# A change to a kernel

A Trainium2 kernel in raw Bass. Each change is traced through the code before it is run; then its result is given, and at the end why.

## The inputs

From the reference program:

~~~python
D_MODEL = 1024
BATCH = 1
SEQ = 512
DEPTH = 1
SSM_WIDTH = D_MODEL // 2
SSM_GROUP = 16
SSM_GROUPS = SSM_WIDTH // SSM_GROUP
SSM_STATE = 64
NSA_HEADS = 8
NSA_KV_GROUPS = 2
HEADS_PER_GROUP = NSA_HEADS // NSA_KV_GROUPS
HEAD_DIM = 64
NSA_WIDTH = NSA_HEADS * HEAD_DIM
CMP_STRIDE = 16
CMP_BLOCK = 2 * CMP_STRIDE
CMP_HIDDEN = 2 * HEAD_DIM
SEL_BLOCK = 64
SEL_TOP_K = 16
WINDOW = 512
Q_BLOCK = 128
D_FF = 4 * D_MODEL
N_MIXERS = 2
KV_WIDTH = 3 * 2 * NSA_KV_GROUPS * HEAD_DIM
IN_WIDTH = SSM_WIDTH + NSA_WIDTH + KV_WIDTH + 3 * NSA_HEADS + N_MIXERS * D_MODEL
EPS = 1e-6
NEG_INF = -1e30
FORCE_BONUS = 1e4
GRID_W = 64
CTX_LEN = 256
D_MIX = D_MODEL
ML_HEADS = 4
ML_HEAD_DIM = 128
ML_WIDTH = ML_HEADS * ML_HEAD_DIM
HG_HEADS = 4
HG_HEAD_DIM = 128
HG_WIDTH = HG_HEADS * HG_HEAD_DIM
ML_COLS = 4 * ML_WIDTH + 4 * ML_HEADS
HG_COLS = 5 * HG_WIDTH
IN_COLS = ML_COLS + HG_COLS
CONV_W = 3
D_FF_2 = 2816
ML_CHUNK = 64
HG_CHUNK = 32
N_MOD = 6
F32 = jnp.float32
def setup_inputs(seed=0):
    out = dict(first_inputs(seed))
    for name, value in second_inputs(seed + 1).items():
        if name != "x":
            out[name + "_2"] = value
    return out
def setup_inputs(seed=0):
    import zlib
    import numpy as np
    out = dict(_drawn_inputs(seed))
    spreads = {}
    factors = {'norm1_g': 6.871,
     'ssm_a_re': 200.0,
     'ssm_a_im': 67.976,
     'ssm_log_dt': 71.592,
     'ssm_b_re': 139.16,
     'ssm_b_im': 132.656,
     'ssm_c_re': 136.72,
     'ssm_c_im': 132.408,
     'ssm_b_glu': 62.05,
     'cmp_pe_k': 8.0,
     'cmp_pe_v': 2.999,
     'q_norm_g': 8.0,
     'k_norm_g': 8.0,
     'norm2_g': 3.147,
     'ctx_2': 5.391,
     'b_mod_2': 2.895,
     'norm1_w_2': 4.337,
     'mlstm_norm_w_2': 56.096,
     'hgrn_lb_logits_2': 24.356,
     'hgrn_norm_w_2': 4.666,
     'c_ctx_2': 4.317,
     'mlstm_conv_w_2': 5.318,
     'norm2_w_2': 8.0}
    for name, (base, spread) in spreads.items():
        noise = np.random.default_rng([zlib.crc32(name.encode()), seed]).standard_normal(out[name].shape)
        drawn = base * np.exp(spread * noise) if base else spread * noise
        out[name] = __import__('jax').numpy.asarray(drawn.astype(out[name].dtype))
    for name, factor in factors.items():
        out[name] = (out[name] * factor).astype(out[name].dtype)
    return out
~~~

## The kernel

This version passes the check below. Parts that the changes do not touch are left out, as marked.

~~~python
import concourse.bass as bass
from concourse import mybir
from contextlib import ExitStack
F32 = mybir.dt.float32
F32R = mybir.dt.float32r
U8 = mybir.dt.uint8
ACT = mybir.ActivationFunctionType
ALU = mybir.AluOpType
AX = mybir.AxisListType
ds = bass.ds
P = 128
T, C, D = 512, 256, 1024
S = C + T
TT, CT, DT = T // P, C // P, D // P
ST = CT + TT
EPS = 1e-6
GROUPS, GROUP, STATE = 32, 16, 64
STEP = P // GROUP
CHUNKS = T // STEP
UT = GROUPS * GROUP // P
# ... lines 21 to 26 left out
FT = FF // P
# ... lines 28 to 47 left out
TILES = (("params", 4), ("x", DT), ("u", UT), ("q", 4), ("kernel", 8), ("bt", 8), ("kv", 6), ("gates", 1),
         ("state", 4), ("v_tok", 2), ("qk_norm", 6), ("y", 4), ("o_nsa", 4), ("glu", UT), ("merge", 32),
         ("out1", DT), ("up1_0", FT // 2), ("down1_0", DT), ("up1_1", FT // 2), ("down1_1", DT),
         ("ctx", 4), ("gate_rows", 2), ("v2", 12), ("gate_cols", 1), ("hg_in", 16), ("hg", 64), ("ml", 32),
         ("out2", DT), ("up2_0", 24), ("down2_0", DT), ("up2_1", 20), ("down2_1", DT), ("final", 8))
CHUNK_OF = (("u", 2), ("q", 2), ("kv", 3), ("mod0", 8), ("cmp", 2), ("mod1", 8), ("mod2", 8), ("glu", 1),
            ("merge", 16), ("out1", 4),
            ("up1_0", 8), ("down1_0", 8), ("up1_1", 8), ("down1_1", 8), ("v2", 4), ("hg_in", 8), ("ml_in", 8),
            ("ml_o", 8), ("out2", 4), ("up2_0", 12), ("down2_0", 8), ("up2_1", 10), ("down2_1", 8))
def offsets(plan):
    at, out = 0, {}
# ... lines 59 to 62 left out
T0, C0 = offsets(TILES), offsets(CHUNK_OF)
BANKS, SLOTS = 4, 2
ARENA = 34 * 1024 - 160
(LOG_DT, DT_, AR_DT, ANGLE, TURNS, SIN_H, SIN, COS, MAG, MAG_STEP, DEN, NR, FR, FI, TMP, _1, _2, _3, _4) = range(19)
PR, PI = 20, 20 + STEP + 1
E1C, E1S, E8C, E8S = 38, 39, 40, 41
S5_TERMS = 44
TWO_PI = 6.283185307179586
TURN_A = 6.28125
TURN_B = 0.0019350051879882812
# ... lines 73 to 80 stand in the diff
SUMS = 2 * SEGS + 16
PRE_F, SUF_B, PRE_B, CTX_F = (2 * SEGS + k for k in (0, 4, 8, 10))
LEVELS = (64, 32, 16, 8, 4, 2, 1)
UNITS = 11
DIAG, PAIRS, HALVES, CONTEXT = 7, 8, 9, 10
ML_AFTER = 1, 3, 3
TINY = 1e-37
class Steps:
    def __init__(self, eng, sem):
        self.eng, self.sem, self.base, self.n = eng, sem, 0, 0
    def mark(self, ins):
        ins.then_inc(self.sem, 1)
        self.n += 1
        return self.base + self.n
    def wait(self, value):
        self.eng.wait_ge(self.sem, value)
# ... lines 97 to 104 left out
def two_block_program(nc, a, out):
    ctx = ExitStack()
    with ctx:
# ... lines 108 to 112 left out
        def sem(name):
            return ctx.enter_context(nc.semaphore(name))
# ... lines 115 to 135 left out
        hT_hi, = parts(hT_hi=(DT, T))
        hT = sb("hT", [P, DT, T])
        ring = sb("ring", [P, SLOTS, DT * 2 * P])
# ... lines 139 to 144 left out
        act_hi, act_lo, h_lo, w_hi, w_lo = parts(act_hi=(FT // 2, T), act_lo=(FT // 2, T), h_lo=(DT, T),
                                                 w_hi=(SLOTS, DT * 2 * P), w_lo=(SLOTS, DT * 2 * P))
        arena = sb("arena", [P, ARENA])
        def area(at, *shape):
            n = 1
            for k in shape:
                n *= k
            v = arena[:, at:at + n]
            names = "abcd"[:len(shape)]
            if len(shape) > 1:
                v = v.rearrange(f"p ({' '.join(names)}) -> p {' '.join(names)}",
                                **{k: s for k, s in zip(names[1:], shape[1:])})
            return v
        K = 1024
# ... lines 159 to 175 left out
        AT = 8 * K + GROUPS * (STEP + 1) * GROUP
# ... lines 177 to 192 left out
        y_ssm = area(8 * K, UT, T)
# ... lines 194 to 205 left out
        N = AT + 2 * K
        qn = area(N, 2, T)
        score = area(N + K, 2, 2, T)
        prob = area(N + 3 * K, 2, 2, T)
        probT = area(N + 5 * K, 2, 2, T)
        bias = area(N + 7 * K, 2, T)
        cscore = area(N + 8 * K, 2, NCMP)
        cprob = area(N + 8 * K + 64, 2, NCMP)
        cprobT = area(N + 8 * K + 128, 2, P)
        cbias = area(N + 8 * K + 384, 2, TT, NCMP)
        stats = area(N + 8 * K + 640, 2, 16)
        kcg = area(N + 8 * K + 672, NCMP)
# ... lines 218 to 226 stand in the diff
        relu2 = root
        ml_q = area(0, MH, T)
        hg_g = area(2 * K, MH, T)
        y_all = area(0, 2 * MH, T)
        ml_k = area(4 * K, MH, S)
        hg_q = area(7 * K, MH, T)
        hg_k = area(9 * K, MH, 2, S)
        sums = area(15 * K, MH, SUMS)
        at = 15 * K + MH * SUMS
# ... lines 236 to 240 left out
        ctx_tok = area(W2, CT, D)
# ... lines 242 to 253 left out
        at = W2 + CT * T + TT * T // 2 + 2 * TT * P
        y_tok = area(at, TT, P)
        squared = area(at + TT * P, TT, P)
        at = W2 + 6 * S
# ... lines 258 to 294 left out
        acc = banks[:BANKS]
# ... lines 296 to 301 left out
        loaded = [sem(f"chunk_loaded{i}") for i in range(SLOTS)]
        chunk_used = sem("chunk_used")
        acc_full = sem("acc_full")
        acc_out = [sem(f"acc_out{i}") for i in range(BANKS)]
        dve_step, act_step, pool_step = sem("dve_step"), sem("act_step"), sem("pool_step")
        consts = sem("consts")
        params, x_in, w_small = sem("params"), sem("x_in"), sem("w_small")
        sq_ready, sq_used = sem("sq_ready"), sem("sq_used")
        rstd_ready, h_ready = sem("rstd_ready"), sem("h_ready")
        s5_exp, s5_angle, s5_sin, s5_small, s5_bbar, pows_ready = (
            sem(n) for n in ("s5_exp", "s5_angle", "s5_sin", "s5_small", "s5_bbar", "pows_ready"))
        ca_ready, rot_ready, decay_ready = (sem(n) for n in ("ca_ready", "rot_ready", "decay_ready"))
        u_out, u_in, toep_zero, toep_in = (sem(n) for n in ("u_out", "u_in", "toep_zero", "toep_in"))
        e_swapped, z_scanned, z_swapped, xprev_ready = (sem(n) for n in ("e_swapped", "z_scanned", "z_swapped", "xprev_ready"))
        y_out, y_in, y_sum, gelu_done, yssm_ready = (sem(n) for n in ("y_out", "y_in", "y_sum", "gelu_done", "yssm_ready"))
        silu_ready, mod_full, mod_out, mod_in, mod_flipped, mod_ready = (
            sem(n) for n in ("silu_ready", "mod_full", "mod_out", "mod_in", "mod_flipped", "mod_ready"))
        mod_stored = [sem(f"mod_stored{k}") for k in range(2)]
        kv_in, blocks_ready = sem("kv_in"), sem("blocks_ready")
        hid_full, hid_ready, kc_full, kc_sq, kc_mean, kc_ready, vc_full, vc_ready = (
            sem(n) for n in ("hid_full", "hid_ready", "kc_full", "kc_sq", "kc_mean", "kc_ready", "vc_full", "vc_ready"))
        qk_sq, qk_rstd, k_normed, k_dup = (sem(n) for n in ("qk_sq", "qk_rstd", "k_normed", "k_dup"))
        qn_ready, score_full, cscore_full, score_ready, prob_ready, cprob_ready = (
            sem(n) for n in ("qn_ready", "score_full", "cscore_full", "score_ready", "prob_ready", "cprob_ready"))
# ... lines 326 to 331 stand in the diff
        ctx_in, h_scaled = sem("ctx_in"), sem("h_scaled")
        g16_ready, rows_in, neg_ready, ln_ready, rows_ready, max_out, cols_ready = (
            sem(n) for n in ("g16_ready", "rows_in", "neg_ready", "ln_ready", "rows_ready", "max_out", "cols_ready"))
        lb_logit, lb_sig, lb_ready, same_ready, ones_ready = (
            sem(n) for n in ("lb_logit", "lb_sig", "lb_ready", "same_ready", "ones_ready"))
        z_ctx, z_ready, f_ready, logf_ready, sums_ready, sums_kept = (
            sem(n) for n in ("z_ctx", "z_ready", "f_ready", "logf_ready", "sums_ready", "sums_kept"))
        diff_ready, exp_ready, kq_ready, hg_o, hg_rstd, hg_y, hg_flipped, hg_done = (
            sem(n) for n in ("diff_ready", "exp_ready", "kq_ready", "hg_o", "hg_rstd", "hg_y", "hg_flipped", "hg_done"))
        max_in, qk_conv, qk_ready, gap_ready, w_ready, p_ready, p_masked, ml_o, ml_h, ml_rstd, ml_y = (
            sem(n) for n in ("max_in", "qk_conv", "qk_ready", "gap_ready", "w_ready", "p_ready", "p_masked", "ml_o",
                             "ml_h", "ml_rstd", "ml_y"))
        conv_ready, silu2_ready, gated_ready, gated_hi_ready, act2_ready = (
            sem(n) for n in ("conv_ready", "silu2_ready", "gated_ready", "gated_hi_ready", "act2_ready"))
        keys_ready = sem("keys_ready")
        out_ready = sem("out_ready")
        def rows(at, name, src, tile=0):
# ... lines 349 to 383 left out
        def value(part):
            return part.bitcast(F32)
# ... lines 386 to 390 left out
        def full(eng, t, more=0):
            eng.wait_ge(acc_full, t + 1 + more)
        def copied(eng, t, more=0):
            eng.wait_ge(acc_out[t % BANKS], t // BANKS + 1 + more)
        def out_of(t, ins):
            ins.then_inc(acc_out[t % BANKS], 1)
        cells = iter(range(2, 24))
        def free(eng, place, n=1):
            cell = tick[:, next(cells)].unsqueeze(1)
            (eng.copy(cell, zero[:]) if eng is nc.scalar else eng.memset(cell, 0.0)).then_inc(place, n)
# ... lines 401 to 403 left out
        def _(sp):
            skipped = [0]
            def load(n, *pairs, i=0, per=0, split=None):
                if split is not None:
                    sp.wait_ge(split_ready, split + 1 + i * per)
                elif n >= SLOTS or per:
                    sp.wait_ge(chunk_used, n - SLOTS + 1 - skipped[0] + i * per)
                for dst, src in pairs:
                    sp.dma_start(dst, src).then_inc(loaded[n % SLOTS], 16)
            def columns(n, w, at, width, **kw):
                dst = ring[:, n % SLOTS, 0:DT * width].rearrange("p (k n) -> p k n", n=width)
                src = w[:, at:at + width] if isinstance(at, int) else w[:, ds(at, width)]
                src = src.rearrange("(k p) n -> p k n", p=P)
                half = DT // 2
                load(n, (dst[:, :half], src[:, :half]), (dst[:, half:], src[:, half:]), **kw)
            x_v = a["x"][0].rearrange("(t p) c -> p t c", p=P)
            for t in range(TT):
                sp.dma_start(x_tok[:, t], x_v[:, t]).then_inc(x_in, 16)
            w_in = a["w_in"][0]
            width = 2 * P
            for n in range(7):
                columns(n, w_in, n * width, width)
            def modulation(g):
                with sp.Fori(0, 4) as i:
                    for k in range(2):
                        columns(C0[f"mod{g}"] + k, a["w_mod_2"][0], i * (2 * width) + (8 * g + k) * width, width, i=i, per=2)
            modulation(0)
            for n in range(2):
                w1 = (a["cmp_wk1"], a["cmp_wv1"])[n][0].rearrange("(k p) n -> p k n", p=P)
                c = C0["cmp"] + n
                dst = ring[:, c % SLOTS, :].rearrange("p (k n) -> p k n", n=P)
                load(c, (dst[:, 0:8], w1[:, 0:8]), (dst[:, 8:16], w1[:, 8:16]))
            modulation(1)
            modulation(2)
            g = C0["glu"]
            w_glu = a["ssm_w_glu"][0].rearrange("(k p) n -> p k n", p=P)
# ... lines 440 to 463 stand in the diff
                with sp.Fori(0, 2) as i:
                    for k in range(4):
                        w = a["w_down"][0][h * FF // 2 + k % 2 * D:h * FF // 2 + (k % 2 + 1) * D, :]
                        columns(n + k, w, i * (2 * width) + k // 2 * width, width, i=i, per=4, split=q + k - 2)
            skipped[0] += SPLITS1 - 1
            w_in2 = a["w_in_2"][0]
            hg_at = mgate_at + 4 * MH
            for m, at in enumerate((hg_at + 3 * MH * P, 2 * MH * P)):
                for k in range(2):
                    n = C0["v2"] + 2 * m + k
                    dst = ring[:, n % SLOTS, :].rearrange("p (k n) -> p k n", k=DT // 2)
                    src = w_in2[k * D // 2:(k + 1) * D // 2, at:at + MH * P].rearrange("(k p) n -> p k n", p=P)
                    load(n, (dst[:, 0:2], src[:, 0:2]), (dst[:, 2:4], src[:, 2:4]),
                         split=SPLITS1 - SLOTS + k if m == 0 else None)
            def pairs(n, w, ats, i, per, split=None):
                dst = ring[:, n % SLOTS, :].rearrange("p (m k n) -> p m k n", m=2, k=DT)
                load(n, *[(dst[:, m], w[:, ds(at, P)].rearrange("(k p) n -> p k n", p=P)) for m, at in enumerate(ats)],
                     i=i, per=per, split=split)
            with sp.Fori(0, MH) as i:
                for k, (m0, m1) in enumerate(((0, 1), (2, 4))):
# ... lines 484 to 487 left out
            with sp.Fori(0, MH) as i:
                for k in range(2):
                    n = C0["ml_o"] + k
                    dst = ring[:, n % SLOTS, 0:DT // 2 * P].rearrange("p (k n) -> p k n", n=P)
# ... lines 492 to 494 left out
            for h, width2 in enumerate(F2_HALF):
# ... lines 496 to 508 left out
                with sp.Fori(0, 2) as i:
                    for k in range(4):
                        dst = ring[:, (n + k) % SLOTS, 0:width2 * P].rearrange("p (k n) -> p k n", n=P)
                        src = a["w_down_2"][0][rows2, ds(i * (4 * P) + k * P, P)].rearrange("(k p) n -> p k n", p=P)
                        half = width2 // 2
                        load(n + k, (dst[:, :half], src[:, :half]), (dst[:, half:], src[:, half:]), i=i, per=4,
                             split=q + k - 2)
            out_v = out[0].rearrange("(t p) c -> p t c", p=P)
            for t in range(TT):
                for k in range(2):
                    copied(sp, T0["final"] + 2 * t + k)
                sp.dma_start(out_v[:, t], out_tok[:, t]).then_inc(stored, 16)
            sp.wait_ge(stored, 16 * TT)
        @block.gpsimd
        def _(pool):
# ... lines 524 to 527 left out
            pool.memset(mean_d[:], 1.0 / D).then_inc(consts, 1)
# ... lines 529 to 593 left out
            pool.wait_ge(merged_ready, 2)
# ... lines 595 to 616 left out
            with pool.Fori(0, MH) as i:
                pool.wait_ge(sums_kept, i + 2)
                for u, m in enumerate(LEVELS):
                    full(pool, unit_tiles(u - 2)[0] if u >= 2 else unit_tiles(CONTEXT - u)[1] - 16, 16 * i)
                    def split(x):
# ... lines 622 to 651 left out
            def low(n, q, more=0):
                pool.wait_ge(hi_ready, q + 1 + more)
                pool.tensor_tensor(w_lo[:, n % SLOTS, :], ring[:, n % SLOTS, :], value(w_hi[:, n % SLOTS, :]), ALU.subtract)\
                    .then_inc(split_ready, 1)
            for k in range(2):
                low(C0["up2_0"] + k, SPLITS1 + k)
            for h, width2 in enumerate(F2_HALF):
# ... lines 659 to 663 left out
                def gated_low(i, j):
                    pool.wait_ge(gated_hi_ready, done + 2 * i + j + 1)
                    pool.tensor_tensor(act_lo[:, ds(2 * i + j, 1), :], gated[:, j].unsqueeze(1),
                                       value(act_hi[:, ds(2 * i + j, 1), :]), ALU.subtract).then_inc(act2_ready, 1)
# ... lines 668 to 694 left out
        def _(pe):
            def claim(t, more=0):
                if t >= BANKS:
                    pe.wait_ge(acc_out[t % BANKS], t // BANKS + more)
            def arrived(n, more=0):
                pe.wait_ge(loaded[n % SLOTS], 32 * (n // SLOTS + 1) + 32 * more)
# ... lines 701 to 704 left out
            def mean_square(ready, used, n):
                for k in range(DT):
                    pe.wait_ge(sq_ready, ready + k + 1)
                    pe.matmul(stat[:, 0:n], mean_d[:], sq[:, k % 2, 0:n], start=k == 0, stop=k == DT - 1)\
                      .then_inc(sq_used, 1)
            def linear(t, n, src, tiles=2, kt=DT, i=0, tile_rounds=0, slot_rounds=0, wait=None):
                arrived(n, i * slot_rounds)
                w = slot(n, kt)
                for m in range(tiles):
                    claim(t + m, i * tile_rounds)
                    for k in range(kt):
                        if wait is not None and m == 0:
                            pe.wait_ge(h_ready, wait + k + 1)
                        ins = pe.matmul(acc[(t + m) % BANKS][:], w[:, k, m * P:(m + 1) * P], src[:, k, :],
                                        start=k == 0, stop=k == kt - 1)
                        if m == 0 and k == 0 and n:
                            ins.then_inc(chunk_used, 1)
                    ins.then_inc(acc_full, 1)
# ... lines 723 to 729 left out
            ins.then_inc(acc_full, 1)
            for m in range(4):
                ins = flip(acc[1][:, 99 * m:99 * (m + 1)], frows[0:99, m, :], 99)
            ins.then_inc(acc_full, 1)
            for k in range(2):
                for m in range(UT):
                    ins = flip(acc[2 + k][:, m * P:(m + 1) * P], cn[:, k, m, :])
                ins.then_inc(acc_full, 1)
            pe.wait_ge(x_in, 16 * TT)
            for c in range(DT):
# ... lines 740 to 743 left out
                ins.then_inc(acc_full, 1)
            mean_square(0, 0, T)
            def projections(name, chunks, start):
                for n in range(chunks):
                    linear(T0[name] + 2 * n, C0[name] + n, hT, wait=start if n == 0 else None)
# ... lines 749 to 751 left out
            for m in range(8):
# ... lines 753 to 757 left out
                ins.then_inc(acc_full, 1)
            pe.wait_ge(pows_ready, 1)
            for m in range(8):
# ... lines 761 to 765 left out
                ins.then_inc(acc_full, 1)
# ... lines 767 to 774 left out
            ins.then_inc(acc_full, 1)
# ... lines 776 to 778 left out
            for m in range(4):
# ... lines 780 to 786 left out
                ins.then_inc(acc_full, 1)
            pe.wait_ge(silu_ready, 2)
            def modulation(g):
                with pe.Fori(0, 4) as i:
                    for k in range(2):
# ... lines 792 to 795 left out
                        for kt in range(DT):
                            ins = pe.matmul(mod_banks[k][0:2, 0:2 * P], silu_c[:, kt, :], w[:, kt, :],
                                            start=kt == 0, stop=kt == DT - 1)
                            if kt == 0:
                                ins.then_inc(chunk_used, 1)
                        ins.then_inc(mod_full, 1)
            modulation(0)
            for kind in range(2):
# ... lines 804 to 806 left out
                for k in range(CMP_BLOCK // 2):
# ... lines 808 to 810 left out
                    if k == 0:
                        ins.then_inc(chunk_used, 1)
                ins.then_inc(hid_full, 1)
            for m in range(2):
# ... lines 815 to 819 left out
                ins.then_inc(acc_full, 1)
            modulation(1)
            for m in range(6):
# ... lines 823 to 825 left out
                pe.matmul(acc[t % BANKS][:], mean_hd[:], sq[:, m % 2, :], start=True, stop=True).then_inc(acc_full, 1)
# ... lines 827 to 839 left out
            for m in range(4):
# ... lines 841 to 847 left out
                ins.then_inc(acc_full, 1)
# ... lines 849 to 893 left out
            for c in range(4):
                t = T0["o_nsa"] + c
                claim(t)
                for m in range(TT):
                    ins = flip(acc[t % BANKS][:, m * P:(m + 1) * P], o_tok[:, m, c * P:(c + 1) * P])
                ins.then_inc(acc_full, 1)
            pe.wait_ge(gelu_done, UT)
            linear(T0["glu"], C0["glu"], gelu_y, tiles=UT, kt=UT)
# ... lines 902 to 927 stand in the diff
                        ins = pe.matmul(out, u[:, n % SLOTS, cols], v[:, k, :],
                                        start=start and k == w[0][0] and m == 0, stop=stop and k == w[-1][0] and m == 2)
# ... lines 930 to 947 stand in the diff
                    for c in range(4):
                        pe.wait_ge(split_ready, q + c + 1 + 4 * i)
                        for m in range(2):
                            b = t + c // 2 * 2 + m
                            if c % 2 == 0:
                                claim(b, i)
                            w = [(k + c % 2 * DT, slice((2 * k + m) * P, (2 * k + m + 1) * P)) for k in range(DT)]
                            ins = product(acc[b % BANKS][:], w, (act_hi, act_lo), n + c, i, m == 0, c % 2 == 0, c % 2 == 1)
                            if c % 2:
                                ins.then_inc(acc_full, 1)
# ... lines 958 to 960 left out
            for c in range(4):
                t = T0["ctx"] + c
                claim(t)
# ... lines 964 to 967 left out
                ins.then_inc(acc_full, 1)
# ... lines 969 to 972 left out
            pe.wait_ge(h_ready, 4 * DT)
            for m, src in enumerate((hT, hcT)):
# ... lines 975 to 979 left out
                ins.then_inc(acc_full, 1)
            for m in range(2):
                n = C0["v2"] + 2 * m
                arrived(n)
                for b in range(ST):
                    t = T0["v2"] + ST * m + b
                    claim(t)
                    for k in range(DT):
# ... lines 988 to 992 left out
                        if (b, k) in ((0, 0), (ST - 1, DT // 2)):
                            ins.then_inc(chunk_used, 1)
                    ins.then_inc(acc_full, 1)
# ... lines 996 to 1005 left out
            ins.then_inc(acc_full, 1)
            with pe.Fori(0, MH) as i:
                t = T0["hg_in"]
                for c in range(2):
# ... lines 1010 to 1012 left out
                    for m in range(2):
                        b = t + 2 * c + m
                        claim(b, i)
                        for k in range(DT):
                            ins = pe.matmul(acc[b % BANKS][:], w[:, m, k, :], hT[:, k, :], start=k == 0, stop=k == DT - 1)
                            if m == 0 and k == 0:
                                ins.then_inc(chunk_used, 1)
                        ins.then_inc(acc_full, 1)
# ... lines 1021 to 1029 left out
            with pe.Fori(0, MH) as i:
                def ml_project(m):
# ... lines 1032 to 1038 left out
                    for k in range(DT):
                        ins = pe.matmul(acc[b % BANKS][:, 0:cols], w[:, k, :], src[:, k, :],
                                        start=k == 0, stop=k == DT - 1)
                        if m < 2 and k == 0:
                            ins.then_inc(chunk_used, 1)
                    ins.then_inc(acc_full, 1)
                for u in range(UNITS):
# ... lines 1046 to 1051 left out
                    for s in range(TT):
# ... lines 1053 to 1057 left out
                        elif u == HALVES:
# ... lines 1059 to 1061 left out
                            if s % 2:
                                ins.then_inc(acc_full, 1)
                        else:
# ... lines 1065 to 1067 left out
                            if d:
                                ins.then_inc(acc_full, 1)
                    if u <= PAIRS:
                        ins.then_inc(acc_full, 1)
# ... lines 1072 to 1098 left out
            with pe.Fori(0, MH) as i:
                t = T0["ml"]
                pe.wait_ge(keys_ready, i + 1)
                for s in range(ST):
                    b = t + s
                    claim(b, 2 * i)
                    pe.matmul(acc[b % BANKS][:], keys[:, s * P:(s + 1) * P], qc[:, ds(i, 1), :].rearrange("p o n -> p (o n)"),
                              start=True, stop=True).then_inc(acc_full, 1)
# ... lines 1107 to 1120 left out
                for c in range(2):
# ... lines 1122 to 1124 left out
                    for k in range(DT // 2):
                        ins = pe.matmul(acc[(t + 6) % BANKS][:], w[:, k, :], hT[:, c * DT // 2 + k, :],
                                        start=c == 0 and k == 0, stop=c == 1 and k == DT // 2 - 1)
                        if k == 0:
                            ins.then_inc(chunk_used, 1)
                ins.then_inc(acc_full, 1)
# ... lines 1131 to 1134 left out
                ins.then_inc(acc_full, 1)
# ... lines 1136 to 1139 left out
            pe.wait_ge(h_ready, 5 * DT)
            for h, width2 in enumerate(F2_HALF):
                n, q, t = C0[f"up2_{h}"], SPLIT0[f"up2_{h}"], T0[f"up2_{h}"]
                with pe.Fori(0, width2 // 2) as i:
                    for c in range(2):
                        pe.wait_ge(split_ready, q + c + 1 + 2 * i)
                        for m in range(2):
# ... lines 1147 to 1149 left out
                            product(acc[b % BANKS][:], w, (hT_hi, h_lo), n + c, i, m == 0, True, True).then_inc(acc_full, 1)
# ... lines 1151 to 1153 left out
                def down(c, i, rows, counts):
                    ins = product(acc[(t + c) % BANKS][:], rows, (act_hi, act_lo), n + c, i, counts,
                                  rows[0] == w[0], rows[-1] == w[-1])
                    if rows[-1] == w[-1]:
                        ins.then_inc(acc_full, 1)
                def chunk(c, i):
                    pe.wait_ge(split_ready, q + c + 1 + 4 * i)
# ... lines 1161 to 1178 left out
            for t in range(TT):
                for k in range(2):
# ... lines 1181 to 1184 left out
                    ins.then_inc(acc_full, 1)
        @block.scalar
        def _(sc):
# ... lines 1188 to 1196 left out
            for dst, src in param_loads:
                sc.dma_start(dst, src).then_inc(params, 16)
            for dst, src in small_loads:
                sc.dma_start(dst, src).then_inc(w_small, 16)
# ... lines 1201 to 1256 left out
            def modulation(g):
                with sc.Fori(0, 4) as i:
                    for k in range(2):
# ... lines 1260 to 1262 left out
                        sc.copy(mod_rows[:, k], mod_banks[k][0:2, 0:2 * P]).then_inc(mod_out, 1)
# ... lines 1264 to 1299 left out
            sc.copy(vc[0:NCMP].rearrange("p g n -> p (g n)"), banks[6][0:NCMP, 0:P]).then_inc(vc_ready, 1)
# ... lines 1301 to 1309 left out
            with sc.Fori(0, KVG) as gi:
# ... lines 1311 to 1322 left out
                for n in range(QUERIES):
# ... lines 1324 to 1328 left out
                        sc.wait_ge(o_full, gi * QUERIES + n - 1)
                    sc.copy(cprobT[0:NCMP, n % 2, :], banks[3][0:NCMP, 0:P])
                    sc.copy(probT[:, n % 2, 1, 0:w], banks[6][:, 0:w]).then_inc(pt_out, 1)
                sc.wait_ge(o_full, gi * QUERIES + QUERIES)
            for k in range(2):
                sc.wait_ge(mod_stored[k], 16 + 16 * 12)
            for m in range(UT):
# ... lines 1336 to 1364 stand in the diff
            inverse_root(rstd[:], stat[:]).then_inc(rstd_ready, 1)
# ... lines 1366 to 1372 stand in the diff
                    for k in range(4):
                        full(sc, t + k, 4 * i)
                        sc.wait_ge(act_ready, 4 * i + FT // 2 * h + k + 1)
                        out_of(t + k, sc.activation(relu[:, k % 2, :], acc[(t + k) % BANKS][:], ACT.Relu))
                        copied(sc, t + k, i)
                        sc.activation(act_hi[:, ds(4 * i + k, 1), :], relu[:, k % 2, :].unsqueeze(1), ACT.Square)\
                          .then_inc(act_hi_ready, 1)
                        if k % 2:
                            high(n + 2 + k // 2, q + 2 + k // 2, 2 * i, i, free=True)
                n, q = C0[f"down1_{h}"], SPLIT0[f"down1_{h}"]
                if h == 0:
                    with sc.Fori(0, 2) as i:
                        for k in range(2, 6):
                            high(n + k, q + k, 4 * i, 2 * i)
                else:
                    for k in range(2, 8):
                        high(n + k, q + k)
            sc.wait_ge(lb_logit, 1)
            sc.activation(lb[:, 0], lb[:, 2], ACT.Sigmoid, scale=-1.0).then_inc(lb_sig, 1)
            sc.activation(lb[:, 1], lb[:, 2], ACT.Sigmoid).then_inc(lb_sig, 1)
# ... lines 1393 to 1405 left out
            def shifted(dst, shift, col, scaled):
                for c in range(DT):
                    sc.wait_ge(h_scaled, scaled + c + 1)
                    sc.activation(dst[:, c, :], dst[:, c, :], ACT.Identity, bias=mod[:, shift * DT + c, col:col + 1])\
                      .then_inc(h_ready, 1)
# ... lines 1411 to 1434 left out
            sc.copy(gcol.rearrange("p d b h -> p (d b h)"), acc[t % BANKS][:, 0:n]).then_inc(cols_ready, 1)
# ... lines 1436 to 1441 left out
            with sc.Fori(0, MH) as i:
# ... lines 1443 to 1465 left out
                sc.copy(sums[:, ds(i, 1), :], sums1.unsqueeze(1)).then_inc(sums_kept, 1)
            sc.wait_ge(sums_kept, MH + 1)
            with sc.Fori(0, MH) as i:
# ... lines 1469 to 1476 left out
                def decay(dst, x, bias=None, sign=1):
                    dst = dst.rearrange("p (a n) -> p a n", n=P) if len(dst.shape) == 2 else dst
# ... lines 1479 to 1517 left out
                for u in range(2, DIAG):
                    exps(u)
                    for m in range(3):
                        if ML_AFTER[m] == u - 1:
                            b = ml_tile(m)
                            full(sc, b, 16 * i)
                            dst = (ml_q[:, ds(i, 1), :], ml_k[:, ds(i, 1), C:], ml_k[:, ds(i, 1), 0:C])[m]
# ... lines 1525 to 1635 left out
        def _(ve):
            step = Steps(ve, dve_step)
            def product(out, x, y):
                return ve.tensor_tensor(out, x, y, ALU.mult)
# ... lines 1640 to 1724 left out
            ve.tensor_tensor(vbar, t0, t1, ALU.subtract).then_inc(s5_bbar, 1)
# ... lines 1726 to 1802 left out
            ve.tensor_tensor(xprev[:, :, 1:], xprev[:, :, 1:], z1[:, :, 0:n], ALU.subtract).then_inc(xprev_ready, 1)
# ... lines 1804 to 1887 left out
                    ve.wait_ge(pt_full, gi * QUERIES + n + 1)
                    ve.tensor_copy(probT[:, n % 2, 0, 0:w], banks[5][:, 0:w]).then_inc(cpt_out, 1)
                combine(QUERIES - 1, weighed)
                step.leave(KVG)
            ve.wait_ge(y_in, 32)
            for m in range(UT):
# ... lines 1894 to 1914 stand in the diff
                        t = T0[name] + k
                        full(ve, t, 4 * i)
                        x = xT[:, ds(4 * i + k, 1), :].rearrange("p a n -> p (a n)")
                        if gain is None:
                            out_of(t, ve.tensor_tensor(x, acc[t % BANKS][:], x, ALU.add))
                        else:
                            out_of(t, ve.scalar_tensor_tensor(x, acc[t % BANKS][:], mod[:, ds(gain * DT + k + 4 * i, 1), 0],
                                                              x, ALU.mult, ALU.add))
            def residual_done(name):
# ... lines 1924 to 1937 stand in the diff
                  .then_inc(h_new_ready, 1)
# ... lines 1939 to 1945 stand in the diff
                with ve.Fori(0, 4) as i:
                    step.enter(i, 4)
                    for k in range(4):
                        copied(ve, t + k, i)
                        step(product(relu2[:, k % 2, :], relu[:, k % 2, :], relu[:, k % 2, :]))
                        ve.wait_ge(act_hi_ready, FT // 2 * h + 4 * i + k + 1)
                        ve.tensor_tensor(act_lo[:, ds(4 * i + k, 1), :], relu2[:, k % 2, :].unsqueeze(1),
                                         value(act_hi[:, ds(4 * i + k, 1), :]), ALU.subtract).then_inc(act_ready, 1)
                        if k % 2:
                            low(n + 2 + k // 2, q + 2 + k // 2, 2 * i)
                    step.leave(4)
                n, q, t = C0[f"down1_{h}"], SPLIT0[f"down1_{h}"], T0[f"down1_{h}"]
                def round_(i, splits):
                    for m in range(2):
                        for k in range(2 * m, 2 * m + 2):
                            if k + 2 < splits:
                                low(n + 2 + k, q + 2 + k, 4 * i)
# ... lines 1963 to 1980 left out
            ve.tensor_tensor(lb[:, 2], logits[:, :, 1], logits[:, :, 0], ALU.subtract).then_inc(lb_logit, 1)
# ... lines 1982 to 2045 left out
            def convolve(chains, done):
                rounds = []
                for chain, (out, src, rows_, col, first) in enumerate(chains):
                    taps = [4] + [k for k in range(TAPS) if k != 4 and (rows_ > 1 or k // 3 == 1)]
                    for n, k in enumerate(taps[1 - first:]):
# ... lines 2051 to 2053 left out
                        ys, xs = slice(max(0, -dy), rows_ - max(0, dy)), slice(max(0, -dx), w - max(0, dx))
# ... lines 2055 to 2237 left out
~~~

## The check

Each version is built for the chip and then run in the instruction-level simulator with its race detector on. The run must end, and the outputs must be finite and agree with the reference within bounds. A version can fail by a data race, a semaphore race, a deadlock, NaN or inf, wrong values, a read of memory that it has not written, or a refusal by the build. The simulator fills memory that was never written with NaN and refuses most reads of bytes that still belong to an earlier tile.

## Change 1, to the kernel above

~~~diff
--- before.py
+++ after.py
@@ -73,8 +73,8 @@
 TURN_C = TWO_PI - TURN_A - TURN_B
 ROUND = 12582912.0
 ATT_STEPS = 136
-SPLITS1 = 32
-SPLIT0 = {name: C0[name] - C0["up1_0"] for name in ("up1_0", "down1_0", "up1_1", "down1_1")}
+SPLITS1 = C0["v2"] - C0["merge"]
+SPLIT0 = {name: C0[name] - C0["merge"] for name in ("merge", "out1", "up1_0", "down1_0", "up1_1", "down1_1")}
 SPLIT0.update((name, C0[name] - C0["up2_0"] + SPLITS1) for name in ("up2_0", "down2_0", "up2_1", "down2_1"))
 F2_HALF = (12, 10)
 SEGS = (P + 1) * ST
@@ -218,9 +218,13 @@
         kkg = area(N + 9 * K, 2, T)
         o_tok = area(6 * K, TT, HEADS * HD)
         y_nsa = area(4 * K, 4, T)
-        merged = area(N, DT, T)
-        sig = area(N + 4 * K, 2, T)
-        prod = area(N + 5 * K, 2, 2, T)
+        merged = area(0, DT, T)
+        sig = area(12 * K, 2, T)
+        prod = area(28 * K, 2, T)
+        mix_hi, mix_lo = h_lo, hT_hi
+        ssm_hi, ssm_lo = act_lo[:, 10:10 + UT], act_lo[:, 0:UT]
+        nsa_hi, nsa_lo = act_lo[:, 4:8], act_hi[:, 8:12]
+        merged_hi, merged_lo = h_lo, act_hi[:, 0:DT]
         h_new = area(8 * K, DT, T)
         assert FT * T + DT * T + 2 * SLOTS * DT * 2 * P == 28 * K
         relu = area(28 * K, 2, T)
@@ -326,6 +330,8 @@
         pt_full, pt_out, cpt_out, o_full, o_ready = (sem(n) for n in ("pt_full", "pt_out", "cpt_out", "o_full", "o_ready"))
         merged_ready, x1_ready, act_hi_ready, act_ready = (
             sem(n) for n in ("merged_ready", "x1_ready", "act_hi_ready", "act_ready"))
+        mix_hi_ready, mix_ready, nsa_hi_ready, merged_hi_ready, merged_parts = (
+            sem(n) for n in ("mix_hi_ready", "mix_ready", "nsa_hi_ready", "merged_hi_ready", "merged_parts"))
         h_new_ready, h_hi_ready = sem("h_new_ready"), sem("h_hi_ready")
         hi_ready, split_ready, split_used = sem("hi_ready"), sem("split_ready"), sem("split_used")
         stored = sem("stored")
@@ -440,24 +446,28 @@
             dst = ring[:, g % SLOTS, :].rearrange("p (k n) -> p k n", k=UT)
             load(g, (dst[:, 0:2], w_glu[:, 0:2]), (dst[:, 2:4], w_glu[:, 2:4]))
             gates_at = gate_at + 3 * HEADS
-            with sp.Fori(0, DT) as i:
-                for m, w in enumerate((a["w_proj_ssm"], a["w_proj_nsa"])):
-                    n = C0["merge"] + m
-                    dst = ring[:, n % SLOTS, 0:12 * P].rearrange("p (k n) -> p k n", n=P)
-                    load(n, (dst[:, 0:DT], w_in[:, ds(i * P + gates_at + m * D, P)].rearrange("(k p) n -> p k n", p=P)),
-                         (dst[:, DT:], w[0][:, ds(i * P, P)].rearrange("(k p) n -> p k n", p=P)), i=i, per=2)
-            def whole(name, w, chunks):
+            def mixer(m, i, split=None):
+                n = C0["merge"] + m
+                dst = ring[:, n % SLOTS, 0:12 * P].rearrange("p (k n) -> p k n", n=P)
+                load(n, (dst[:, 0:DT], w_in[:, ds(i * P + gates_at + m * D, P)].rearrange("(k p) n -> p k n", p=P)),
+                     (dst[:, DT:], (a["w_proj_ssm"], a["w_proj_nsa"])[m][0][:, ds(i * P, P)].rearrange("(k p) n -> p k n", p=P)),
+                     i=i, per=2, split=split)
+            with sp.Fori(0, 1) as i:
+                for m in range(2):
+                    mixer(m, i)
+            with sp.Fori(1, DT) as i:
+                for m in range(2):
+                    mixer(m, i, split=m - 2)
+            def whole(name, w, chunks, split=None):
                 with sp.Fori(0, chunks // 2) as i:
                     for k in range(2):
-                        columns(C0[name] + k, w, i * (2 * width) + k * width, width, i=i, per=2)
-            whole("out1", a["w_out"][0], 4)
+                        columns(C0[name] + k, w, i * (2 * width) + k * width, width, i=i, per=2,
+                                split=None if split is None else split + k - 2)
+            whole("out1", a["w_out"][0], 4, SPLIT0["out1"])
             for h in range(2):
                 n, q = C0[f"up1_{h}"], SPLIT0[f"up1_{h}"]
                 w = a["w_up"][0][:, h * FF // 2:(h + 1) * FF // 2]
-                if h == 0:
-                    for k in range(2):
-                        columns(n + k, w, k * width, width)
-                with sp.Fori(1 - h, 4) as i:
+                with sp.Fori(0, 4) as i:
                     for k in range(2):
                         columns(n + k, w, i * (2 * width) + k * width, width, i=i, per=2, split=q + k - 2)
                 n, q = C0[f"down1_{h}"], SPLIT0[f"down1_{h}"]
@@ -902,26 +912,6 @@
             pe.wait_ge(yssm_ready, UT)
             for c in range(4):
                 copied(pe, T0["o_nsa"] + c)
-            with pe.Fori(0, DT) as i:
-                for m in range(2):
-                    n = C0["merge"] + m
-                    arrived(n, i)
-                    w = ring[:, n % SLOTS, 0:12 * P].rearrange("p (k n) -> p k n", n=P)
-                    for j, (at, kt, src) in enumerate(((0, DT, hT), (DT, 4, (y_ssm, y_nsa)[m]))):
-                        t = T0["merge"] + 2 * m + j
-                        claim(t, i)
-                        for k in range(kt):
-                            ins = pe.matmul(acc[t % BANKS][:], w[:, at + k, :], src[:, k, :], start=k == 0, stop=k == kt - 1)
-                            if j == 0 and k == 0:
-                                ins.then_inc(chunk_used, 1)
-                        ins.then_inc(acc_full, 1)
-            def looped(name, src, rounds):
-                with pe.Fori(0, rounds) as i:
-                    for k in range(2):
-                        linear(T0[name] + 2 * k, C0[name] + k, src, i=i, tile_rounds=1, slot_rounds=1)
-            pe.wait_ge(merged_ready, DT + 1)
-            looped("out1", merged, 2)
-            mean_square(DT + 6, DT, T)
             def product(out, w, x, n, more, q, start, stop):
                 for k, cols in w:
                     for m, (u, v) in enumerate(((w_hi, x[0]), (w_hi, x[1]), (w_lo, x[0]))):
@@ -930,18 +920,38 @@
                         if q and k == w[0][0] and m == 0:
                             ins.then_inc(split_used, 1)
                 return ins
-            for h in range(2):
-                n, q, t = C0[f"up1_{h}"], SPLIT0[f"up1_{h}"], T0[f"up1_{h}"]
-                with pe.Fori(0, 4) as i:
+            pe.wait_ge(mix_ready, 1 + UT)
+            with pe.Fori(0, DT) as i:
+                for m in range(2):
+                    n = C0["merge"] + m
+                    pe.wait_ge(split_ready, m + 1 + 2 * i)
+                    ys = ((ssm_hi, ssm_lo), (nsa_hi, nsa_lo))[m]
+                    for j, (at, kt, x) in enumerate(((0, DT, (mix_hi, mix_lo)), (DT, 4, ys))):
+                        t = T0["merge"] + 2 * m + j
+                        claim(t, i)
+                        w = [(k, slice((at + k) * P, (at + k + 1) * P)) for k in range(kt)]
+                        product(acc[t % BANKS][:], w, x, n, i, j == 0, True, True).then_inc(acc_full, 1)
+            def wide(name, x, rounds):
+                n, q, t = C0[name], SPLIT0[name], T0[name]
+                with pe.Fori(0, rounds) as i:
                     for c in range(2):
                         pe.wait_ge(split_ready, q + c + 1 + 2 * i)
                         for m in range(2):
                             b = t + 2 * c + m
                             claim(b, i)
-                            if h == 0 and c == 0 and m == 0:
-                                pe.wait_ge(h_ready, 2 * DT)
                             w = [(k, slice((2 * k + m) * P, (2 * k + m + 1) * P)) for k in range(DT)]
-                            product(acc[b % BANKS][:], w, (hT_hi, h_lo), n + c, i, m == 0, True, True).then_inc(acc_full, 1)
+                            product(acc[b % BANKS][:], w, x, n + c, i, m == 0, True, True).then_inc(acc_full, 1)
+            pe.wait_ge(merged_parts, DT)
+            wide("out1", (merged_hi, merged_lo), 2)
+            mean_square(DT + 6, DT, T)
+            def looped(name, src, rounds):
+                with pe.Fori(0, rounds) as i:
+                    for k in range(2):
+                        linear(T0[name] + 2 * k, C0[name] + k, src, i=i, tile_rounds=1, slot_rounds=1)
+            for h in range(2):
+                if h == 0:
+                    pe.wait_ge(h_ready, 2 * DT)
+                wide(f"up1_{h}", (hT_hi, h_lo), 4)
                 n, q, t = C0[f"down1_{h}"], SPLIT0[f"down1_{h}"], T0[f"down1_{h}"]
                 pe.wait_ge(act_ready, 2 + (h + 1) * FT // 2)
                 with pe.Fori(0, 2) as i:
@@ -1336,29 +1346,40 @@
                 sc.wait_ge(y_sum, m + 1)
                 sc.activation(gelu_y[:, m, :].rearrange("p (j s) -> p s j", s=STEP), yT[:, m], ACT.Gelu_apprx_tanh)\
                   .then_inc(gelu_done, 1)
+            sc.copy(mix_hi[:], hT[:]).then_inc(mix_hi_ready, 1)
             for c in range(4):
                 t = T0["o_nsa"] + c
                 full(sc, t)
-                out_of(t, sc.copy(y_nsa[:, c, :], acc[t % BANKS][:]))
+                sc.copy(nsa_hi[:, c, :], acc[t % BANKS][:]).then_inc(nsa_hi_ready, 1)
             sc.wait_ge(gelu_done, UT)
             for m in range(UT):
                 t = T0["glu"] + m
                 full(sc, t)
                 out_of(t, sc.activation(yT[:, m].rearrange("p s j -> p (s j)"), acc[t % BANKS][:], ACT.Sigmoid,
                                         bias=vcol("ssm_b_glu", m)))
-            with sc.Fori(0, DT) as i:
-                sc.wait_ge(merged_ready, i + 1)
-                for m in range(2):
-                    t = T0["merge"] + 2 * m
-                    full(sc, t, 4 * i)
-                    out_of(t, sc.activation(sig[:, m, :], acc[t % BANKS][:], ACT.Sigmoid))
             def high(n, q, more=0, slots=0, free=False):
                 sc.wait_ge(loaded[n % SLOTS], 32 * (n // SLOTS + 1) + 32 * slots)
                 if not free:
                     sc.wait_ge(split_used, q + more)
                 sc.copy(w_hi[:, n % SLOTS, :], ring[:, n % SLOTS, :]).then_inc(hi_ready, 1)
+            n = C0["merge"]
+            high(n, 0, free=True)
+            for m in range(UT):
+                sc.wait_ge(yssm_ready, m + 1)
+                sc.copy(ssm_hi[:, m, :], y_ssm[:, m, :]).then_inc(mix_hi_ready, 1)
+            with sc.Fori(0, DT) as i:
+                for m in range(2):
+                    high(n + 1 + m, 1 + m, 2 * i, i)
+                    t = T0["merge"] + 2 * m
+                    full(sc, t, 4 * i)
+                    sc.wait_ge(merged_ready, i + 1)
+                    out_of(t, sc.activation(sig[:, m, :], acc[t % BANKS][:], ACT.Sigmoid))
             sc.wait_ge(merged_ready, DT + 1)
-            high(C0["up1_0"], 0, free=True)
+            for c in range(DT):
+                sc.copy(merged_hi[:, c, :], merged[:, c, :]).then_inc(merged_hi_ready, 1)
+            for k in range(1, 4):
+                high(C0["out1"] + k, SPLIT0["out1"] + k)
+            high(C0["up1_0"], SPLIT0["up1_0"])
             sc.wait_ge(x1_ready, 1)
             squares(xT, T, DT)
             sc.wait_ge(sq_used, 2 * DT)
@@ -1366,7 +1387,7 @@
             for c in range(DT):
                 sc.wait_ge(h_new_ready, c + 1)
                 sc.copy(hT_hi[:, c, :], h_new[:, c, :]).then_inc(h_hi_ready, 1)
-            high(C0["up1_0"] + 1, 1, free=True)
+            high(C0["up1_0"] + 1, SPLIT0["up1_0"] + 1, free=True)
             for h in range(2):
                 n, q, t = C0[f"up1_{h}"], SPLIT0[f"up1_{h}"], T0[f"up1_{h}"]
                 with sc.Fori(0, 4) as i:
@@ -1894,21 +1915,44 @@
                 y = yT[:, m].rearrange("p s j -> p (s j)")
                 ve.scalar_tensor_tensor(y, y_us[:, m].rearrange("p s j -> p (s j)"), vcol("ssm_d", m), y, ALU.mult, ALU.add)\
                   .then_inc(y_sum, 1)
+            ve.wait_ge(mix_hi_ready, 1)
+            ve.tensor_tensor(mix_lo[:], hT[:], value(mix_hi[:]), ALU.subtract).then_inc(mix_ready, 1)
+            for c in range(4):
+                t = T0["o_nsa"] + c
+                ve.wait_ge(nsa_hi_ready, c + 1)
+                out_of(t, ve.tensor_tensor(nsa_lo[:, c, :], acc[t % BANKS][:], value(nsa_hi[:, c, :]), ALU.subtract))
             for m in range(UT):
                 copied(ve, T0["glu"] + m)
                 product(y_ssm[:, m, :], gelu_y[:, m, :], yT[:, m].rearrange("p s j -> p (s j)")).then_inc(yssm_ready, 1)
+            for m in range(UT):
+                ve.wait_ge(mix_hi_ready, m + 2)
+                ve.tensor_tensor(ssm_lo[:, m, :], y_ssm[:, m, :], value(ssm_hi[:, m, :]), ALU.subtract).then_inc(mix_ready, 1)
+            def low(n, q, more=0):
+                ve.wait_ge(hi_ready, q + 1 + more)
+                ve.tensor_tensor(w_lo[:, n % SLOTS, :], ring[:, n % SLOTS, :], value(w_hi[:, n % SLOTS, :]), ALU.subtract)\
+                  .then_inc(split_ready, 1)
+            free(ve, chunk_used)
             free(ve, merged_ready)
+            n = C0["merge"]
+            low(n, 0)
             with ve.Fori(0, DT) as i:
-                ve.wait_ge(merged_ready, i + 1)
                 for m in range(2):
+                    low(n + 1 + m, 1 + m, 2 * i)
                     t = T0["merge"] + 2 * m + 1
                     copied(ve, t - 1, i)
                     full(ve, t, 4 * i)
-                    out_of(t, product(prod[:, 0, m, :], sig[:, m, :], acc[t % BANKS][:]))
+                    ve.wait_ge(merged_ready, i + 1)
+                    out_of(t, product(prod[:, m, :], sig[:, m, :], acc[t % BANKS][:]))
                 for m in range(2):
                     copied(ve, T0["merge"] + 2 * m + 1, i)
-                ve.tensor_tensor(merged[:, ds(i, 1), :], prod[:, 0, 0:1, :], prod[:, 0, 1:2, :], ALU.add)\
+                ve.tensor_tensor(merged[:, ds(i, 1), :], prod[:, 0:1, :], prod[:, 1:2, :], ALU.add)\
                   .then_inc(merged_ready, 1)
+            for c in range(DT):
+                ve.wait_ge(merged_hi_ready, c + 1)
+                ve.tensor_tensor(merged_lo[:, c, :], merged[:, c, :], value(merged_hi[:, c, :]), ALU.subtract)\
+                  .then_inc(merged_parts, 1)
+            for k in range(1, 4):
+                low(C0["out1"] + k, SPLIT0["out1"] + k)
             def residual(name, rounds, gain=None):
                 with ve.Fori(0, rounds) as i:
                     for k in range(4):
@@ -1924,14 +1968,9 @@
                 for k in range(BANKS):
                     copied(ve, T0[name] + DT - BANKS + k)
                 ve.memset(tick[:, 1:2], 0.0).then_inc(x1_ready, 1)
-            def low(n, q, more=0):
-                ve.wait_ge(hi_ready, q + 1 + more)
-                ve.tensor_tensor(w_lo[:, n % SLOTS, :], ring[:, n % SLOTS, :], value(w_hi[:, n % SLOTS, :]), ALU.subtract)\
-                  .then_inc(split_ready, 1)
             residual("out1", 2)
             residual_done("out1")
-            free(ve, chunk_used)
-            low(C0["up1_0"], 0)
+            low(C0["up1_0"], SPLIT0["up1_0"])
             ve.wait_ge(rstd_ready, 2)
             for c in range(DT):
                 ve.scalar_tensor_tensor(h_new[:, c, :], xT[:, c, :], vcol("norm2_g", c), rstd[:], ALU.mult, ALU.mult)\
@@ -1939,7 +1978,7 @@
             for c in range(DT):
                 ve.wait_ge(h_hi_ready, c + 1)
                 ve.tensor_tensor(h_lo[:, c, :], h_new[:, c, :], value(hT_hi[:, c, :]), ALU.subtract).then_inc(h_ready, 1)
-            low(C0["up1_0"] + 1, 1)
+            low(C0["up1_0"] + 1, SPLIT0["up1_0"] + 1)
             free(ve, act_ready, 2)
             for h in range(2):
                 n, q, t = C0[f"up1_{h}"], SPLIT0[f"up1_{h}"], T0[f"up1_{h}"]
~~~

### Trace

1. The hunks in order.
 - Constants: `SPLITS1 = C0["v2"] - C0["merge"]`, `SPLIT0` gains merge and out1.
 - Areas: `merged` at 0, `sig` at 12K, `prod` at 28K (2×T), and aliases `mix_hi=h_lo`, `mix_lo=hT_hi`, `ssm_hi=act_lo[10:14]`, `ssm_lo=act_lo[0:4]`, `nsa_hi=act_lo[4:8]`, `nsa_lo=act_hi[8:12]`, `merged_hi=h_lo`, `merged_lo=act_hi[0:8]`.
 - Semaphores: five new ones.
 - SP: merge, out1 and up1 loads gated by `split_ready`.
 - PE: merge and out1 become three-product matmuls.
 - ScalarE: `mix_hi`, `nsa_hi`, `ssm_hi`, `high` for merge and out1, `merged_hi`.
 - VectorE: the matching low parts, `low` for each chunk, `free(ve, chunk_used)` moved ahead of merge.

2. Chunk counts. merge 16, out1 4, up1_0 8, down1_0 8, up1_1 8, down1_1 8 give SPLITS1 = 52. SPLIT0: merge 0, out1 16, up1_0 20, down1_0 28, up1_1 36, down1_1 44. Before, 32 splits ran from up1_0. `skipped[0] += SPLITS1 - 1` now skips 51, and PE no longer increments `chunk_used` for those 52 chunks, while `free(ve, chunk_used)` adds one. The arithmetic holds.

3. SP loads for merge. `mixer(m, 0)` in `Fori(0, 1)` has no split: wait `chunk_used >= n - 1 + i*2`. C0: u 0, q 2, kv 4, mod0 7, cmp 15, mod1 17, mod2 25, glu 33, merge 34. For n=34 the wait is 33; PE increments for every chunk except 0, so chunks 1..32 give 32 and glu gives 33. Chunk 34 uses slot 0, last held by chunk 32: 32 increments are the use of chunk 32, and 33 is the start of chunk 33. The convention is that the first matmul of chunk n means n-1 is finished, so 33 frees slot 0. For n=35 the wait is 34: 33 from PE plus one from `free(ve, chunk_used)`. That free must come after glu's matmuls finish. VectorE has passed `copied(ve, T0["glu"] + m)` for all m, and each copy follows `acc_full`. Chunk 33 is therefore read out. Is the value 33 also meetable by the free? It can come only after glu's results, hence after PE's 33. No ambiguity.

4. Split gating. For i=1, m=0: `split=-2`, wait `split_ready >= -2+1+1*2 = 1`. i=1, m=1: -1+1+2 = 2. Chunk 36 reloads slot 0 once split 0 is done; `low` reads the ring after `high` has copied it, so both readers are done. i=7, m=1: 14. out1, split=16: k=0, i=0: 16+0-2+1 = 15; k=1: 16; i=1: 17, 18. up1_0: q=20, k=0: 19, 20, and so on. In each case this is count n-2+1. The sequence is right.

5. `high` waits. Merge chunk 0: `high(n, 0, free=True)` waits `loaded[0] >= 32*(34//2+1) = 576`. Each column chunk gives two 16s. In the loop `high(n+1+m, 1+m, 2*i, i)`: m=0: chunk 35, slot 1, 32*18+32i, `split_used >= 1+2i`; m=1: chunk 36, slot 0, 32*19+32i, `split_used >= 2+2i`. At i=7, m=1 this is chunk 50, which is out1 chunk 0, with split index 16. Then `range(1, 4)` handles out1 1..3, and `high(C0["up1_0"], 20)` waits `split_used >= 20`.

6. Who increments `split_used`? `product` has `if q and k == w[0][0] and m == 0`. It fires on the first matmul of each chunk where q is true: `j == 0` for merge, `m == 0` for wide. Chunk c's first matmul makes c+1. `high(35, 1)` waits 1: PE has started chunk 34. That overwrites w_hi slot 1, not chunk 34's slot 0. `high(36, 2)` waits 2: chunk 35 started, so 34's matmuls are done, since MATMULs complete in order. Good. `high(up1_0 + 1, 21, free=True)` skips its wait: slot 1 was out1 chunk 3, index 19. ScalarE has by then passed `rstd` waits (`sq_used`, `h_new_ready`) that follow `x1_ready`, which needs all out1 tiles. Closed. `high(up1_0, 20)` needs split_used 20, out1 chunk 3 started: given once `low` 19 is done by VectorE. VectorE performs `low` for 17..19 before `residual`. Does `low` 19 stall? `high` 19 needs `split_used >= 19`, that is PE started out1 chunk 2 (index 18).

7. Does PE reach out1 chunk 2 without VectorE? out1 has T tiles 0..3 per round: chunk 0 gives tiles 0,1, chunk 1 tiles 2,3, chunk 2 tiles 4,5. `claim(b, i)` for tile 4, the first tile of round 1 at i=1, waits `acc_out[t%4] >= t//4 + 1`. That is, round 0's tile 0 must have been read out by `residual("out1", 2)`. In PE's `wide`, `claim(b, i)` precedes `product`, whose first matmul gives `split_used`. So PE starts index 18 only after VectorE's residual has released bank 0. VectorE's program order is `for k in range(1, 4): low(C0["out1"] + k, 16 + k)` and only afterwards `residual("out1", 2)`.
 - `low` 17 waits `hi_ready >= 18`; `high(out1+1, 17)` waits `split_used >= 17`: PE started index 16, fine.
 - `low` 18 waits `high(out1+2, 18)`: `split_used >= 18`, PE started index 17. Tiles 2,3 in round 0 claim banks freed by merge. Fine.
 - `low` 19 waits `hi_ready >= 20`; `high(out1+3, 19)` waits `split_used >= 19`: index 18 must start, which needs `acc_out` of bank 0 from `residual`.

8. Can any other engine or count let this through? `out_of` on out1 tiles appears only in `residual` with `gain` None or a value, which comes after the `low` loop. T0["out1"] in tiles: the bank counts in `claim` are `t // BANKS + i`. For i=0 the claim is the total releases before this tile in that bank; for i=1 one more. The merge releases sum exactly to t//BANKS, because each tile gets one `out_of`: merge tiles 32, four per trip, two by ScalarE and two by VectorE. The o_nsa tiles have one each, now by VectorE only. No surplus exists. Is t divisible by 4? The PE order uses `claim(b, i)` with 4 tiles per trip, so tile 4 reuses tile 0's bank whatever the offset.

9. Is the index requirement truly on `split_used` 19? `high(n, q)` calls `sc.wait_ge(split_used, q + more)`, q = SPLIT0["out1"] + 3 = 19. `split_used` total: merge gives 16; out1 chunk 0, 1 give 18; chunk 2 gives the 19th. Its `product` comes after `claim`. The cycle is: VectorE `low` 19 → ScalarE `high` 19 → PE first matmul of out1 chunk 2 → `claim` of bank → VectorE `residual`, behind `low` 19. SP is not involved: chunk 53's load waits `split_ready >= 18`, satisfied.

10. Remaining places. `merged_ready` counts: one free, then 8, so `DT + 1` = 9 fits. `mix_ready`: 1+4 waited, given. `copied(ve, T0["o_nsa"] + c)` no longer matters for `y_nsa`. `merged` at 0..4K overlaps earlier arena data; its past readers lie in lines partly left out. `sig` at 12K..13K lies past `y_ssm` 8K..10K. `h_lo` as `merged_hi` overwrites `mix_hi` after `merged_ready` 9, which follows all merge products. No earlier failure than step 9 is visible.

11. Forecast: the four-way wait in step 9 depends on no timing and holds on every schedule. Any race over arena aliases would only be possible. The run should stop with VectorE, ScalarE and PE waiting in the out1 stage.

Verdict before the run: it deadlocks (chance of passing: 4 in 100).

### Result

The version deadlocked.

~~~text
DeadlockException: Deadlock detected!
simulate(): machine quiescent with 43 timeline(s) still parked — deadlock:
  core 0 I-1038: parked on SemWait { wait: SyncWait { sync_type: semaphore, id: 175, ant_name: Some("x1_ready"), wait_mode: sem_ge_imm, wait_value: Some(2), wait_reg: None }, receive_overhead_ns: 35 }
  core 0 I-10906: parked on SemWait { wait: SyncWait { sync_type: semaphore, id: 186, ant_name: Some("split_ready"), wait_mode: sem_ge_reg, wait_value: None, wait_reg: Some("SP_tmp_290") }, receive_overhead_ns: 0 }
  core 0 I-2750: parked on SemWait { wait: SyncWait { sync_type: semaphore, id: 107, ant_name: Some("acc_out3"), wait_mode: sem_ge_reg, wait_value: None, wait_reg: Some("PE_tmp_2747") }, receive_overhead_ns: 29 }
~~~

## Trying a fix

Step 9 found it: VectorE is held in low 19 before residual. The message fits. Its x1_ready wait for 2, split_ready wait and acc_out3 wait are on registers or later stages, so all are likely downstream. Low 19 belongs between the two residual rounds.

~~~diff
--- before.py
+++ after.py
@@ -1952,8 +1952,8 @@
                 ve.tensor_tensor(merged_lo[:, c, :], merged[:, c, :], value(merged_hi[:, c, :]), ALU.subtract)\
                   .then_inc(merged_parts, 1)
-            for k in range(1, 4):
+            for k in range(1, 3):
                 low(C0["out1"] + k, SPLIT0["out1"] + k)
-            def residual(name, rounds, gain=None):
-                with ve.Fori(0, rounds) as i:
+            def residual(name, rounds, gain=None, first=0):
+                with ve.Fori(first, rounds) as i:
                     for k in range(4):
                         t = T0[name] + k
@@ -1969,5 +1969,7 @@
                     copied(ve, T0[name] + DT - BANKS + k)
                 ve.memset(tick[:, 1:2], 0.0).then_inc(x1_ready, 1)
-            residual("out1", 2)
+            residual("out1", 1)
+            low(C0["out1"] + 3, SPLIT0["out1"] + 3)
+            residual("out1", 2, first=1)
             residual_done("out1")
             low(C0["up1_0"], SPLIT0["up1_0"])
~~~

Low 17 and 18 need only splits 16 and 17 started. Round 0 then frees all four banks, so split 18 starts, `split_used` reaches 19, and high 19 and low 19 follow before round 1. Counts stay as they were: eight tiles, three low parts. The remaining risk is a second fault in the stages never reached, such as `up1_0` over the aliased areas; the printed waits there look ordered, which keeps the odds good. Chance of passing: 84 in 100.

The patched version passed the check.

The pass confirms the cause: with round 0 drained first, the program runs to its end with right values; it was not run on a chip. The patch cures the cycle and keeps the three-product out1. `low` 19 now follows all four tiles of round 0, though one release lets split 18 start. The first try's "so all are likely downstream" is false for `acc_out3`: that wait is PE's own link in the cycle.

## Why change 1 failed

The deciding rule comes from the code: a wait may not stand ahead of the release that enables it on an in-order engine. In `wide`, `claim(b, i)` stands before the matmul that raises `split_used`. Before the change out1 ran without splits, and VectorE's first `low` came after `residual_done("out1")`. The Trainium skill's page on debugging hangs names unsatisfiable semaphore waits as a cause, so a chip would hang too (not run).

The trace in hindsight. The forecast was right. Steps 7 and 9 decided it, with step 8 ruling out a spare bank release.

Step 7 is wrong in one detail, "VectorE's residual has released bank 0". Summing `TILES` puts out1 at tile 99, so the bank is 99 % 4 = 3, and PE's claim in round 1 waits for 99 // 4 + 1 = 25. Tiles 3 to 95 of that bank give 24, and the 25th comes only from `residual`. The last bullet of step 7 repeats the slip in "needs `acc_out` of bank 0", though step 8's argument "whatever the offset" still holds. SP's wait on `split_ready` fits up1_0's second chunk, which needs 20 while 19 have come.

Step 10 quotes the `o_nsa` wait as `copied(ve, ...)`, but the code has `copied(pe, T0["o_nsa"] + c)`. It is PE's wait, and it now holds the merge matmuls until VectorE has written `nsa_lo`.

Step 10's pass over the arena aliases rested partly on left-out lines. The patched version has the same aliases and completed under the race detector. Step 3's count of `chunk_used` also crossed some left-out lines.

To carry over. When a pipelined split step is moved ahead of the code that drains an accumulator bank, on one in-order engine, follow its operand wait back through the other engines. See whether the matmul it depends on must first claim a bank that the same engine releases later.
